# A change to a kernel

A Trainium2 kernel in raw Bass for eight cores. Each change is traced through the code before it is run; then its result is given, and at the end why.

## The inputs

From the reference program:

~~~python
D_MODEL = 2048
BATCH = 1
SEQ = 512
DEPTH = 1
CHUNK = 64
Q_BLOCK = 128
N_ATTN_HEADS = 8
ATTN_HEAD_DIM = 64
ATTN_V_DIM = 2 * ATTN_HEAD_DIM
ATTN_WIDTH = N_ATTN_HEADS * ATTN_V_DIM
CONV_WIDTH = D_MODEL - ATTN_WIDTH
CONV_GROUPS = 8
CONV_K = 3
D_FF = (8 * D_MODEL + 3 * 256 - 1) // (3 * 256) * 256
ROPE_THETA = 10000.0
EPS = 1e-6
SUBLN_EPS = 1e-5
QK_COLS = N_ATTN_HEADS * 2 * ATTN_HEAD_DIM
IN_COLS = 2 * QK_COLS + ATTN_WIDTH + 3 * CONV_WIDTH
kernel_name = "hybrid_diffattn_shortconv_block"
_drawn_inputs = setup_inputs
def setup_inputs(seed: int = 0) -> dict:
    key = jax.random.key(seed)
    ks = jax.random.split(key, 16)
    f32 = jnp.float32
    nrm = lambda k, shape, s: jax.random.normal(k, shape, f32) * s
    return {
        "x": jax.random.normal(ks[0], (BATCH, SEQ, D_MODEL), f32),
        "attn_norm_w": 1.0 + nrm(ks[1], (DEPTH, D_MODEL), 0.02),
        "w_in": nrm(ks[2], (DEPTH, D_MODEL, IN_COLS), D_MODEL ** -0.5),
        "q_norm_w": 1.0 + nrm(ks[3], (DEPTH, ATTN_HEAD_DIM), 0.02),
        "k_norm_w": 1.0 + nrm(ks[4], (DEPTH, ATTN_HEAD_DIM), 0.02),
        "lambda_q1": nrm(ks[5], (DEPTH, ATTN_HEAD_DIM), 0.1),
        "lambda_k1": nrm(ks[6], (DEPTH, ATTN_HEAD_DIM), 0.1),
        "lambda_q2": nrm(ks[7], (DEPTH, ATTN_HEAD_DIM), 0.1),
        "lambda_k2": nrm(ks[8], (DEPTH, ATTN_HEAD_DIM), 0.1),
        "subln_w": 1.0 + nrm(ks[9], (DEPTH, ATTN_V_DIM), 0.02),
        "conv_w": nrm(ks[10], (DEPTH, CONV_K, CONV_WIDTH), CONV_K ** -0.5),
        "w_out": nrm(ks[11], (DEPTH, D_MODEL, D_MODEL), D_MODEL ** -0.5),
        "ffn_norm_w": 1.0 + nrm(ks[12], (DEPTH, D_MODEL), 0.02),
        "w_gate": nrm(ks[13], (DEPTH, D_MODEL, D_FF), D_MODEL ** -0.5),
        "w_up": nrm(ks[14], (DEPTH, D_MODEL, D_FF), D_MODEL ** -0.5),
        "w_down": nrm(ks[15], (DEPTH, D_FF, D_MODEL), D_FF ** -0.5),
    }
def setup_inputs(seed=0):
    import zlib
    import numpy as np
    out = dict(_drawn_inputs(seed))
    spreads = {}
    factors = {'q_norm_w': 4.83,
     'k_norm_w': 6.155,
     'lambda_q1': 8.0,
     'lambda_k2': 3.214,
     'subln_w': 5.561,
     'ffn_norm_w': 4.991}
    for name, (base, spread) in spreads.items():
        noise = np.random.default_rng([zlib.crc32(name.encode()), seed]).standard_normal(out[name].shape)
        drawn = base * np.exp(spread * noise) if base else spread * noise
        out[name] = __import__('jax').numpy.asarray(drawn.astype(out[name].dtype))
    for name, factor in factors.items():
        out[name] = (out[name] * factor).astype(out[name].dtype)
    return out
~~~

## The kernel

This version passes the check below. Parts that the changes do not touch are left out, as marked.

~~~python
import numpy as np
import concourse.bass as bass
from concourse import mybir
F32, F32R = mybir.dt.float32, mybir.dt.float32r
ALU = mybir.AluOpType
ACT = mybir.ActivationFunctionType
AX = mybir.AxisListType
P = 128
CORES = 8
D = 2048
SEQ = 512
HEADS = 8
DK = 64
DV = 128
WIDTH = HEADS * DV
FF = 5632
CHUNK = 64
OWN = SEQ // CORES
assert OWN == CHUNK
CONV_K = 3
HALO = CONV_K - 1
CONV_ROWS = OWN + HALO
EPS = 1e-6
SUBLN_EPS = 1e-5
LAMBDA_INIT = 0.8 - 0.6 * float(np.exp(0.0))
ROPE_THETA = 10000.0
SCALE = DK ** -0.5
MASKED = -2.0 ** 100
ST = SEQ // P
KT = D // P
NB = 512
UK = 4
UNIT = UK * NB
FT = FF // P
FB = FF // NB
CT = WIDTH // P
TAPS = CONV_K * CT
COLUMNS = TAPS + 1 + 2 * KT + 1
QUAD = 32
LINE = 8 * DK
FIRST_PART = " ".join(f"K{b}.{m}" for m in range(KT // 2) for b in range(2)) + """
# ... lines 42 to 46 left out
WHERE = [(w[:2], int(w[3:])) for w in FIRST_PART.split()]
WHERE += [(f"O{b}", 2 * half + m) for half in range(2) for b in range(D // NB) for m in range(2)]
_rest = [f"{w}{j}" for j in range(FB) for w in "GU"] + [f"D{b}" for b in range(D // NB)]
WHERE += [(b, m) for b in _rest for m in range((FT if b[0] == "D" else KT) // UK)]
UNITS = len(WHERE)
def rows_of(b):
    return UK // 2 if b[0] == "K" else UK
UNIT_OF = {w: u for u, w in enumerate(WHERE)}
NUNITS, FIRST, LAST = {}, {}, {}
for _u, (_b, _m) in enumerate(WHERE):
    FIRST.setdefault(_b, _u)
    LAST[_b] = _u
    NUNITS[_b] = _m + 1
BLOCKS = [b for b in sorted(LAST, key=LAST.get) if b[0] not in "KX"]
ORDER = {b: n for n, b in enumerate(BLOCKS)}
K_END = LAST["K1"] + 1
SIDE = (6, 7)
SCORE_BANKS = (4, 5)
COMBINE_BANK = 7
X_BANKS = 4
BANK = {"Q0": 0, "Q1": 1, "C0": 2, "H0": 0, "C1": 2, "H1": 0, "B0": 2, "B1": 3, "V0": 4, "V1": 5}
HALO_BANK = {"C0": 3, "H0": 1, "C1": 3, "H1": 1}
BANK_BEFORE = {"H0": "Q1", "C1": "C0", "H1": "H0", "B0": "C1", "B1": "C1", "X0": "B1"}
_users = {}
for _b in sorted(FIRST, key=FIRST.get):
    if _b[0] in "OGUD":
        BANK[_b] = int(_b[1:]) if _b[0] == "O" else len(BANK) % 4
        if BANK[_b] in _users:
            BANK_BEFORE[_b] = _users[BANK[_b]]
        _users[BANK[_b]] = _b
STACKED = [b for b in BLOCKS]
STACK_NO = {b: n for n, b in enumerate(STACKED)}
HALO_NO = {b: n for n, b in enumerate(b for b in BLOCKS if b[0] in "CH")}
NEVER = UNITS
RING = 16
STREAM = 5
RAW_PLACES = [("ring", n, 0, NEVER) for n in range(STREAM, RING)]
RAW_PLACES += [("keys", n, 0, UNIT_OF["Q0", 3]) for n in range(2)]
RAW_PLACES += [("ring", n, K_END, NEVER) for n in range(STREAM)]
RAW_PLACES += [("rot", 1, LAST["X0"] + 1, NEVER), ("q", 0, UNIT_OF["O2", 0] + 1, NEVER)]
RAW_FULL = len(RAW_PLACES)
RAW_PLACES += [("rot", n / 2, 0, LAST["K0"] + 1 if n < 2 else K_END) for n in range(4)]
RAW_PLACES += [("ring", 4.5, 0, K_END)]
HI_PLACES = [("rot", 1, UNIT_OF["C0", 3], NEVER), ("q", 0, LAST["C1"] + 1, NEVER)]
HI_FULL = len(HI_PLACES)
HI_PLACES += [("ring", n, 0, K_END) for n in (3, 3.5, 4)]
XT = 3
XT_RAW, XT_HI = (0, 0.5, 1), (1.5, 2, 2.5)
XT_FREE = [0] * XT + [UNIT_OF["K1", m] + 1 for m in range(KT // 2 - XT)]
def slots(places, full, units):
    free, turns = [p[2] for p in places], [0] * len(places)
    slot, free_from, turn = [0] * UNITS, [0] * UNITS, [0] * UNITS
    for u in units:
        own = range(full, len(places)) if WHERE[u][0][0] == "K" else range(full)
        n = min((n for n in own if u < places[n][3]), key=lambda n: (free[n], places[n][3]))
        slot[u] = n
        free_from[u] = free[n]
        free[n] = u + 1
        turns[n] += 1
        turn[u] = turns[n]
    return slot, free_from, turn
SPLIT_UNITS = [u for u, (b, _m) in enumerate(WHERE) if b[0] in "KX"]
SPLIT_NO = {u: n for n, u in enumerate(SPLIT_UNITS)}
SLOT, SLOT_FREE, SLOT_TURN = slots(RAW_PLACES, RAW_FULL, range(UNITS))
HI_SLOT, HI_FREE, _ = slots(HI_PLACES, HI_FULL, SPLIT_UNITS)
LOADS = []
_other = sorted(range(K_END, UNITS), key=lambda u: (SLOT_FREE[u], u))
for _m in range(KT // 2):
    LOADS += [("T", _m), ("U", UNIT_OF["K0", _m]), ("U", UNIT_OF["K1", _m])]
    if _m >= 2:
        LOADS += [("U", u) for u in _other[:2]]
        del _other[:2]
    if _m >= KT // 2 - ST:
        LOADS.append(("S", _m - KT // 2 + ST))
LOADS += [("U", u) for u in _other]
BASE = 1152
Q_TURN_AT = ("C0", 3, 2)
K_TURN_AT = {("Q0", 3, 0): (0, 0), ("Q1", 2, 0): (0, 1), ("C0", 0, 2): (1, 0), ("C0", 2, 0): (1, 1)}
SCORE_AT = {("H0", 0, 1): 0, ("H0", 1, 1): 1, ("H0", 2, 1): 2, ("H0", 3, 1): 3,
            ("C1", 0, 1): 4, ("C1", 1, 1): 5, ("C1", 2, 1): 6, ("C1", 3, 1): 7}
COMBINE_AT = {("H0", 1, 2): 0, ("H0", 2, 2): 1, ("H0", 3, 2): 2, ("C1", 0, 2): 3,
              ("C1", 1, 2): 4, ("C1", 2, 2): 5, ("C1", 3, 2): 6, ("H1", 0, 2): 7}
GATED_TURN_AT = {("C1", 2, 0): 0, ("B0", 2, 0): 1}
B_TURN_AT = {("B1", 1, 0): 0, ("X0", 0, 1): 1}
ATTN_SQUARE_AT, ATTN_SUM_AT, ATTN_NORM_AT, ATTN_TURN_AT, ATTN_PLACE_AT = ("O0", 0), ("O0", 1), ("O1", 0), ("O2", 0, 0), ("O2", 0)
RESID_LOAD_AT = UNIT_OF["O0", 0]
def token_order(core):
    own = list(range(core * OWN, (core + 1) * OWN))
    halo = [(core * OWN - HALO + n) % SEQ for n in range(HALO)]
    first = own + halo
    return np.array(first + [t for t in range(SEQ) if t not in first])
def rope_tables(order):
    freq = (ROPE_THETA ** (-np.arange(0, DK, 2, dtype=np.float32) / np.float32(DK))).astype(np.float32)
    angle = order.astype(np.float32)[:, None] * freq[None, :]
    cos, sin = np.cos(angle), np.sin(angle)
    both = np.stack([np.concatenate([cos, cos], 1), np.concatenate([-sin, sin], 1)]).astype(np.float32)
    return np.ascontiguousarray(both.reshape(2, ST, P, DK).transpose(2, 0, 1, 3))
def key_mask(order, core):
    return np.where(order // CHUNK <= core, 0.0, MASKED).astype(np.float32)
def halo_keep(core):
    keep = np.ones((P, 1), np.float32)
    if core == 0:
        keep[OWN:CONV_ROWS] = 0.0
    return keep
def build(nc, x, x_t, columns, line_in, w_in, w_out, w_gate, w_up, w_down, rope_cs, out):
    K = 1024
    cursor = [BASE]
    def region(size):
        start = cursor[0]
        cursor[0] += size
        return start
    def at(name, offset, shape, dt=F32):
        return nc.alloc_sbuf_tensor_at(name, shape, dt, offset=offset)
# ... lines 160 to 164 left out
    ring = region(RING * 4 * UNIT)
# ... lines 166 to 203 left out
    gated = [at("gated0", q_area, [P, NB]), at("gated1", mixed_area, [P, NB])]
    halo_part = [at("halo_part0", bottom_area, [P, NB]), at("halo_part1", bottom_area + 2 * K, [P, NB]),
                 at("halo_part2", mixed_area, [P, NB])]
    areas = {"ring": ring, "rot": rot, "q": q_area, "keys": keys}
    def home(place):
        return areas[place[0]] + int(place[1] * 4 * UNIT)
    def size(n, full):
        return [P, UNIT if n < full else UNIT // 2]
    w_raw = [at(f"w_raw{n}", home(p), size(n, RAW_FULL)) for n, p in enumerate(RAW_PLACES)]
    w_lo = [at(f"w_lo{n}", home(p), size(n, RAW_FULL), F32R) for n, p in enumerate(RAW_PLACES)]
    w_hi = [at(f"w_hi{n}", home(p), size(n, HI_FULL), F32R) for n, p in enumerate(HI_PLACES)]
    xt_raw = [at(f"xt_raw{n}", home(("ring", i)), [P, 2, SEQ]) for n, i in enumerate(XT_RAW)]
    xt_lo = [at(f"xt_lo{n}", home(("ring", i)), [P, 2, SEQ], F32R) for n, i in enumerate(XT_RAW)]
    xt_hi = [at(f"xt_hi{n}", home(("ring", i)), [P, 2, SEQ], F32R) for n, i in enumerate(XT_HI)]
    x_nat = [at("x_nat0", soft, [P, D]), at("x_nat1", q_area, [P, D])]
    small = region(12 * K)
    at_small = [small]
    def col(name, shape):
        n = 4 * int(np.prod(shape[1:]))
        t = at(name, at_small[0], shape)
        at_small[0] += -(-n // 32) * 32
        assert at_small[0] <= small + 12 * K
        return t
    ident = col("ident", [P, P])
    ident2 = col("ident2", [P, OWN])
    ones = at("ones", b_area, [1, P])
    line = at("line", conv_area, [1, LINE + SEQ])
    sel = col("sel", [P, 2, OWN])
    mask_r = at("mask_r", at_small[0], [1, SEQ], F32R)
    at_small[0] += 4 * SEQ
    ones_r = at("ones_r", at_small[0], [1, P], F32R)
    at_small[0] += 4 * P
# ... lines 236 to 262 left out
    bank = nc.alloc_psum_tensor("bank", [P, 8, NB], F32)
    def z_bank(k):
        return bank[:, k % X_BANKS, :].rearrange("p (h q) -> p h q", q=OWN)
    LINE_BANK = 7
    sem = nc.alloc_semaphore
# ... lines 268 to 272 left out
    s_x = [sem(f"x_loaded{t}") for t in range(ST)]
    s_raw = [sem(f"w_raw_loaded{n}") for n in range(len(RAW_PLACES))]
    s_resid = sem("resid_loaded")
    s_out = sem("out_written")
    s_hi = sem("w_hi_made")
    s_lo = sem("w_lo_made")
    s_used = sem("w_unit_used")
    s_evac = sem("block_taken_out")
    s_kout = sem("keys_taken_out")
    s_bottom = sem("low_rows_copied")
    s_top = sem("row_halves_added")
    s_halo = sem("halo_parts_copied")
    s_halo_sum = sem("halo_parts_added")
    s_halo_zero = sem("halo_columns_zeroed")
    s_ident = sem("ident_steps")
    s_ident2 = sem("ident2_made")
    s_half = sem("half_power_made")
    s_tables = sem("rope_tables_made")
    s_ssq = sem("row_ssq_made")
    s_rstd = sem("row_rstd_steps")
    s_xt = [sem(f"turned_x_loaded{n}") for n in range(XT)]
    s_xt_hi = sem("turned_x_hi_made")
    s_xt_lo = sem("turned_x_lo_made")
    s_own = sem("own_made")
    s_taps = sem("taps_loaded")
    s_lam = sem("lambda_steps")
    s_lam_exp = sem("lambda_exp")
    s_coef = sem("coef_made")
    s_zero = sem("q_diag_zeroed")
    s_ksq = sem("k_squares_made")
    s_krot = sem("k_rotation_steps")
    s_kms = sem("k_mean_square_steps")
    s_krstd = sem("k_rstd_made")
    s_knorm = sem("k_normed")
    s_kturn = sem("k_turned")
# ... lines 308 to 349 left out
    WIN = {"Q": 0, "K": 2, "V": 4, "B": 6, "C": 8, "H": 10}
    SOURCE = {"O": w_out, "G": w_gate, "U": w_up, "D": w_down}
    def source(u):
        b, m = WHERE[u]
        if b[0] in WIN:
            w = w_in[WIN[b[0]] + int(b[1:])]
            n = UK // rows_of(b)
            return w[m // n][:, m % n * UNIT // n:(m % n + 1) * UNIT // n]
        if b[0] == "X":
            return x.rearrange("(t p) (m d) -> m p t d", p=P, d=NB)[m]
        return SOURCE[b[0]][int(b[1:]), m]
    def norm_col(k):
        return taps[:, TAPS + 1 + k:TAPS + 2 + k]
    def ffn_norm_cols(b):
        k = TAPS + 1 + KT + 4 * b
        return taps[:, k:k + 4].unsqueeze(2).to_broadcast([P, 4, OWN])
    def rest_of(u):
        cols = slice(0, rows_of(WHERE[u][0]) * NB)
        return w_lo[SLOT[u]][:, cols], w_raw[SLOT[u]][:, cols], w_hi[HI_SLOT[u]][:, cols].bitcast(F32)
    def halves(a):
        return a.rearrange("p (g e) -> p g e", e=DK)
    block = nc.Block()
    with block:
        @block.sync
        def _(sp):
            def load(u):
                if SLOT_FREE[u] > 0:
                    sp.wait_ge(s_used, SLOT_FREE[u])
                dst = w_raw[SLOT[u]][:, 0:rows_of(WHERE[u][0]) * NB]
                if WHERE[u][0][0] == "X":
                    dst = dst.rearrange("p (t d) -> p t d", d=NB)
                sp.dma_start(dst, source(u)).then_inc(s_raw[SLOT[u]], 16)
            def load_turned(m):
                if XT_FREE[m] > 0:
                    sp.wait_ge(s_used, XT_FREE[m])
                src = x_t[:, 2 * m * SEQ:2 * (m + 1) * SEQ].rearrange("p (k s) -> p k s", s=SEQ)
                sp.dma_start(xt_raw[m % XT][:, :, :], src).then_inc(s_xt[m % XT], 16)
            def load_rows(t):
                if t >= 2:
                    sp.wait_ge(s_ssq, t - 1)
                sp.dma_start(x_nat[t % 2][:, :], x[t * P:(t + 1) * P, :]).then_inc(s_x[t], 16)
            sp.dma_start(taps[:, :], columns).then_inc(s_taps, 16)
            for n, (kind, u) in enumerate(LOADS):
                if kind == "T":
                    load_turned(u)
                elif kind == "S":
                    load_rows(u)
                else:
                    load(u)
                if n == 0:
                    sp.dma_start(line[:, :], line_in).then_inc(s_line, 16)
                if n == 6:
                    sp.dma_start(cs[:, :, :, :], rope_cs).then_inc(s_cs, 16)
            for b in range(D // NB):
                sp.wait_ge(s_evac, ORDER[f"D{b}"] + 1)
                sp.dma_start(out[:, b * NB:(b + 1) * NB], resid[:, b * NB:(b + 1) * NB]).then_inc(s_out, 16)
            sp.wait_ge(s_out, 16 * (D // NB))
        @block.gpsimd
        def _(pool):
# ... lines 409 to 414 left out
            pool.wait_ge(s_half, 1)
            pool.wait_ge(s_taps, 16)
            pool.wait_ge(s_halo_zero, 1)
            for m in range(KT // 2):
                pool.wait_ge(s_xt[m % XT], 16 * (m // XT + 1))
                ks = slice(2 * m, 2 * m + 2)
                weight = taps[:, TAPS + 1 + 2 * m:TAPS + 3 + 2 * m].unsqueeze(2)
                pool.tensor_tensor(own_t[:, ks, :], xt_raw[m % XT][:, :, 0:OWN], weight.to_broadcast([P, 2, OWN]),
                                   ALU.mult).then_inc(s_own, 1)
                pool.tensor_tensor(halo_t[:, ks, 0:HALO], xt_raw[m % XT][:, :, OWN:CONV_ROWS], weight.to_broadcast([P, 2, HALO]),
                                   ALU.mult).then_inc(s_own, 1)
            for t in range(ST):
                r = x_rstd[:, t:t + 1]
# ... lines 428 to 437 left out
            def k_norm(b, pair):
                n = 2 * b + pair
                ts = slice(2 * pair, 2 * pair + 2)
                pool.wait_ge(s_kms, 2 * n + 2)
                pool.tensor_tensor(k_rstd[:, n % 2, :], k_rstd[:, n % 2, :], half_power[:, :], ALU.pow).then_inc(s_krstd, 1)
                pool.wait_ge(s_krot, 4 * n + 4)
                pool.wait_ge(s_krstd, n + 1)
                both = rot_a[:, b, ts, :].rearrange("p t (g e) -> p (t g) e", e=DK)
                pool.tensor_tensor(both, both, k_rstd[:, n % 2, :].unsqueeze(2).to_broadcast([P, 16, DK]),
                                   ALU.mult).then_inc(s_knorm, 1)
# ... lines 448 to 452 left out
            def convolve(b):
                g = CT // 2
                dst = conv[:, b * g:(b + 1) * g, :]
                pool.wait_ge(s_gt, 2 * b + 2)
                def tap(j):
                    return taps[:, j * CT + b * g:j * CT + (b + 1) * g].unsqueeze(2).to_broadcast([P, g, OWN])
                steps = 2 * CONV_K - 1
                pool.tensor_tensor(dst, gated_t[:, :, 0:OWN], tap(0), ALU.mult).then_inc(s_conv, 1)
                for j in range(1, CONV_K):
                    pool.wait_ge(s_conv, steps * b + 2 * j - 1)
                    pool.tensor_tensor(conv_tmp[:, :, :], gated_t[:, :, j:j + OWN], tap(j), ALU.mult).then_inc(s_conv, 1)
                    pool.wait_ge(s_conv, steps * b + 2 * j)
                    pool.tensor_tensor(dst, dst, conv_tmp[:, :, :], ALU.add).then_inc(s_conv, 1)
            for b in range(2):
                convolve(b)
# ... lines 468 to 474 left out
        def _(act):
            def hi(u):
                act.wait_ge(s_raw[SLOT[u]], 16 * SLOT_TURN[u])
                if HI_FREE[u] > 0:
                    act.wait_ge(s_used, HI_FREE[u])
                b, m = WHERE[u]
                cols = slice(0, rows_of(b) * NB)
                act.activation(w_hi[HI_SLOT[u]][:, cols], w_raw[SLOT[u]][:, cols], ACT.Copy).then_inc(s_hi, 1)
            def x_square(t):
                act.wait_ge(s_x[t], 16)
                act.activation(x_nat[t % 2][:, :], x_nat[t % 2][:, :], ACT.Square,
                               accum_out=x_ssq[:, t:t + 1]).then_inc(s_ssq, 1)
            def turned_hi(m):
                act.wait_ge(s_xt[m % XT], 16 * (m // XT + 1))
                if XT_FREE[m] > 0:
                    act.wait_ge(s_used, XT_FREE[m])
                for kk in range(2):
                    act.activation(xt_hi[m % XT][:, kk, :], xt_raw[m % XT][:, kk, :], ACT.Copy,
                                   scale=norm_col(2 * m + kk)).then_inc(s_xt_hi, 1)
            def copy_bottom(name):
                n = STACK_NO[name]
                act.wait_ge(s_used, LAST[name] + 1)
                if n >= 2:
                    act.wait_ge(s_evac, ORDER[STACKED[n - 2]] + 1)
                act.activation(bottom[:, n % 2, :], bank[OWN:P, BANK[name], :], ACT.Copy).then_inc(s_bottom, 1)
            def copy_halo(name):
                if HALO_NO[name] > 0:
                    act.wait_ge(s_halo_sum, 3 * HALO_NO[name])
                for part, q in zip(halo_part, (0, 1, 3)):
                    rows_ = slice(q * QUAD, q * QUAD + HALO)
                    act.activation(part[OWN:CONV_ROWS, :], bank[rows_, HALO_BANK[name], :], ACT.Copy).then_inc(s_halo, 1)
            def keys_out(b):
                act.wait_ge(s_used, LAST[f"K{b}"] + 1)
                if b == 0:
                    act.wait_ge(s_rstd, 2 * ST)
                for t in range(ST):
                    act.activation(rot_a[:, b, t, :], bank[:, 4 * b + t, :], ACT.Copy, scale=x_rstd[:, t:t + 1]).then_inc(s_kout, 1)
                    if t % 2 == 1:
                        k_square(b, t // 2)
            def k_square(b, pair):
                act.wait_ge(s_kout, ST * b + 2 * (pair + 1))
                if b > 0:
                    act.wait_ge(s_kms, 2 * pair + 1)
                act.activation(k_sq[pair][:, :, :], rot_a[:, b, 2 * pair:2 * pair + 2, :], ACT.Square).then_inc(s_ksq, 1)
            def k_out(b, pair):
                for n in range(2):
                    act.wait_ge(s_kturn, 2 * (2 * b + pair) + n + 1)
                    dst = k_t[:, 4 * b + 2 * n:4 * b + 2 * n + 2, pair * 2 * P:(pair + 1) * 2 * P]
                    act.activation(dst, bank[:, SIDE[n], :].rearrange("p (h s) -> p h s", h=2), ACT.Copy).then_inc(s_kt, 1)
            def q_square():
                act.wait_ge(s_evac, ORDER["Q1"] + 1)
                act.wait_ge(s_kms, 8)
                act.activation(q_sq[:, :], q_nat[:, :], ACT.Square).then_inc(s_qsq, 1)
            def q_out():
                act.wait_ge(s_qturn, 1)
                act.wait_ge(s_zero, 1)
                src = bank[:, SCORE_BANKS[0], :].rearrange("p (h s) -> p h s", s=OWN)
                for c in range(2):
                    half = slice(c * DK, (c + 1) * DK)
                    act.activation(q_diag[half, :, c * OWN:(c + 1) * OWN], src[half, :, :], ACT.Copy).then_inc(s_qd, 1)
            def exp(h):
                e = h % 2
                act.wait_ge(s_peak, 2 * h + 2)
                if h >= 2:
                    act.wait_ge(s_comb, h - 1)
                act.activation(probs[:, e, :], bank[:, SCORE_BANKS[e], :], ACT.Exp, bias=neg_peak[:, e:e + 1], scale=SCALE,
                               accum_out=total[:, e:e + 1]).then_inc(s_exp, 1)
            def a_round(half):
                heads = slice(half * HEADS // 2, (half + 1) * HEADS // 2)
                act.wait_ge(s_at, heads.stop)
                act.wait_ge(s_kturn, 4)
                act.activation(a_hi[:, :, heads, :], a_t[:, :, heads, :], ACT.Copy).then_inc(s_a_hi, 1)
            def z_out(k):
                m, kk = divmod(k, UK)
                if m >= 2:
                    act.wait_ge(s_used, UNIT_OF["V1", m - 2] + 1)
                if kk < UK - 1:
                    act.wait_ge(s_z, (UK - 1) * m + kk + 1)
                else:
                    act.wait_ge(s_used, UNIT_OF["X0", m] + 1)
                act.activation(z_t[:, k % (2 * UK), :, :], z_bank(k), ACT.Copy, scale=norm_col(k)).then_inc(s_z_out, 1)
            def o_square():
                act.wait_ge(s_evac, ORDER["V1"] + 1)
                act.activation(o_sq[:, :], o_nat[:, :], ACT.Square).then_inc(s_osq, 1)
            def resid_square(b):
                act.wait_ge(s_evac, ORDER[f"O{b}"] + 1)
                if b > 0:
                    act.wait_ge(s_rpart, b)
                act.activation(r_sq[:, :], resid[:, b * NB:(b + 1) * NB], ACT.Square,
                               accum_out=r_part[0:OWN, b:b + 1]).then_inc(s_rpart, 1)
            def silu(j):
                act.wait_ge(s_evac, ORDER[f"G{j}"] + 1)
                if j > 0:
                    act.wait_ge(s_hid, j)
                else:
                    act.wait_ge(s_frstd, 2)
                act.activation(silu_g[:, :], g_nat[:, j % 2, :], ACT.Silu, scale=r_ssq[0:OWN, :]).then_inc(s_silu, 1)
            def hid_out(j):
                act.wait_ge(s_hturn, j + 1)
                src = bank[:, SIDE[j % 2], 0:4 * OWN].rearrange("p (k s) -> p k s", s=OWN)
                act.activation(hid_t[:, 4 * j:4 * j + 4, :], src, ACT.Copy).then_inc(s_hid_t, 1)
            act.wait_ge(s_taps, 16)
            for m in range(KT // 2):
                turned_hi(m)
                hi(UNIT_OF["K0", m])
                hi(UNIT_OF["K1", m])
                if m == 0:
                    act.wait_ge(s_ones, 1)
                    act.activation(ones_r[:, :], ones[:, :], ACT.Copy).then_inc(s_ones_r, 1)
                    act.wait_ge(s_line, 16)
                    act.activation(mask_r[:, :], line[:, LINE:LINE + SEQ], ACT.Copy).then_inc(s_mask, 1)
                if m >= KT // 2 - ST:
                    x_square(m - KT // 2 + ST)
            act.wait_ge(s_lam, 2)
            act.activation(lam_exp[:, :], lam_sum[:, :], ACT.Exp).then_inc(s_lam_exp, 1)
            keys_out(0)
            keys_out(1)
            k_out(0, 0)
# ... lines 593 to 611 left out
            a_round(1)
            hi(UNIT_OF["X0", 0])
            hi(UNIT_OF["X0", 1])
            copy_bottom("H1")
            copy_halo("H1")
            copy_bottom("B0")
            copy_bottom("B1")
            for k in range(KT):
                z_out(k)
                if k == UK - 1 or k == 2 * UK - 1:
                    hi(UNIT_OF["X0", k // UK + 2])
            copy_bottom("V0")
            copy_bottom("V1")
            def take_up(v):
                b, m = WHERE[v]
                i = int(b[1:])
                last = m == NUNITS[b] - 1
                if last:
                    copy_bottom(b)
                if (b, m) == ATTN_SQUARE_AT:
                    o_square()
                if v == RESID_LOAD_AT:
                    act.wait_ge(s_used, LAST["X0"] + 1)
                    act.dma_start(resid[:, :], x[0:OWN, :]).then_inc(s_resid, 16)
                if b[0] == "O" and i > 0 and m == 2:
                    resid_square(i - 1)
                if b == "G0" and m == 0:
                    resid_square(D // NB - 1)
                if b[0] == "U" and m == 0:
                    silu(i)
                if b[0] == "G" and i > 0 and m == 1:
                    hid_out(i - 1)
                if b == "D0" and m == 1:
                    hid_out(FB - 1)
            for v in range(FIRST["O0"], UNITS):
                take_up(v)
        @block.vector
        def _(dve):
            def lo(u):
                dve.wait_ge(s_hi, SPLIT_NO[u] + 1)
                dst, src, high = rest_of(u)
                dve.tensor_tensor(dst, src, high, ALU.subtract).then_inc(s_lo, 1)
            def turned_lo(m):
                if m == 0:
                    dve.wait_ge(s_taps, 16)
                dve.wait_ge(s_own, 2 * m + 2)
                for kk in range(2):
                    k = 2 * m + kk
                    dve.wait_ge(s_xt_hi, k + 1)
                    dve.scalar_tensor_tensor(out=xt_lo[m % XT][:, kk, :], in0=xt_raw[m % XT][:, kk, :], scalar=norm_col(k),
                                             in1=xt_hi[m % XT][:, kk, :].bitcast(F32), op0=ALU.mult,
                                             op1=ALU.subtract).then_inc(s_xt_lo, 1)
            def add_bottom(dst, name):
                n = STACK_NO[name]
                dve.wait_ge(s_bottom, n + 1)
                dve.tensor_tensor(dst, bank[0:OWN, BANK[name], :], bottom[:, n % 2, :], ALU.add).then_inc(s_evac, 1)
            def sum_halo(dst, name):
                n = HALO_NO[name]
                rows_ = slice(OWN, CONV_ROWS)
                dve.wait_ge(s_halo, 3 * n + 3)
                dve.tensor_tensor(dst[rows_, :], bank[rows_, HALO_BANK[name], :], halo_part[0][rows_, :],
                                  ALU.add).then_inc(s_halo_sum, 1)
                for j in (1, 2):
                    dve.wait_ge(s_halo_sum, 3 * n + j)
                    dve.tensor_tensor(dst[rows_, :], dst[rows_, :], halo_part[j][rows_, :], ALU.add).then_inc(s_halo_sum, 1)
            def add_resid(name, step):
                n = STACK_NO[name]
                cols = resid[:, int(name[1:]) * NB:(int(name[1:]) + 1) * NB]
                dve.wait_ge(s_used, LAST[name] + 1)
                dve.tensor_tensor(cols, bank[0:OWN, BANK[name], :], cols, ALU.add).then_inc(s_res, 1)
                dve.wait_ge(s_res, step + 1)
                dve.wait_ge(s_bottom, n + 1)
                dve.tensor_tensor(cols, bottom[:, n % 2, :], cols, ALU.add).then_inc(s_evac, 1)
            def rotate(dst_a, dst_b, src, cos, sin, counter, before):
                h = DK // 2
                dve.tensor_tensor(dst_b[..., 0:h], src[..., h:DK], sin[..., 0:h], ALU.mult).then_inc(counter, 1)
                dve.tensor_tensor(dst_b[..., h:DK], src[..., 0:h], sin[..., h:DK], ALU.mult).then_inc(counter, 1)
                dve.wait_ge(counter, before + 2)
                dve.tensor_tensor(dst_a, src, cos, ALU.mult).then_inc(counter, 1)
            def k_rotate(b, pair):
                n = 2 * b + pair
                ts = slice(2 * pair, 2 * pair + 2)
                dve.wait_ge(s_ksq, n + 1)
                if n > 0:
# ... lines 696 to 723 left out
            def q_norm():
                shape = [OWN, 16, DK]
                qa = halves(q_a[:, :])
                dve.wait_ge(s_qrot, 4)
                dve.wait_ge(s_qrstd, 1)
                dve.scalar_tensor_tensor(out=qa, in0=qa, scalar=x_rstd[0:OWN, 0:1],
                                         in1=q_ssq[0:OWN, :].unsqueeze(2).to_broadcast(shape),
                                         op0=ALU.mult, op1=ALU.mult).then_inc(s_qrot, 1)
            def softmax_peak(h):
                e = h % 2
                dve.wait_ge(s_scores, h + 1)
                if h >= 2:
                    dve.wait_ge(s_exp, h - 1)
                dve.tensor_reduce(peak[:, e:e + 1], bank[:, SCORE_BANKS[e], :], AX.X, ALU.max).then_inc(s_peak, 1)
                dve.wait_ge(s_peak, 2 * h + 1)
                dve.tensor_scalar(neg_peak[:, e:e + 1], peak[:, e:e + 1], -SCALE, None, ALU.mult).then_inc(s_peak, 1)
            def softmax_share(h):
                e = h % 2
                dve.wait_ge(s_exp, h + 1)
                dve.reciprocal(share[:, e:e + 1], total[:, e:e + 1]).then_inc(s_share, 1)
                dve.wait_ge(s_share, 2 * h + 1)
                dve.tensor_tensor(share[:, e:e + 1], share[:, e:e + 1], coef[:, :], ALU.mult).then_inc(s_share, 1)
                dve.wait_ge(s_share, 2 * h + 2)
                if h >= 2:
                    dve.wait_ge(s_comb, h - 1)
                dve.tensor_scalar(sel[:, e, :], ident2[:, :], share[:, e:e + 1], None, ALU.mult).then_inc(s_sel, 1)
            def a_out(h):
                dve.wait_ge(s_comb, h + 1)
                dve.tensor_tensor(a_t[:, :, h, :], bank[:, COMBINE_BANK, 0:ST * OWN].rearrange("p (t q) -> p t q", q=OWN),
                                  x_rstd[:, :].unsqueeze(2).to_broadcast([P, ST, OWN]), ALU.mult).then_inc(s_at, 1)
            def a_rest(half):
                heads = slice(half * HEADS // 2, (half + 1) * HEADS // 2)
                dve.wait_ge(s_a_hi, half + 1)
                dve.tensor_tensor(a_lo[:, :, heads, :], a_t[:, :, heads, :], a_hi[:, :, heads, :].bitcast(F32),
                                  ALU.subtract).then_inc(s_a_lo, 1)
            def c_out(b):
                if b > 0:
                    dve.wait_ge(s_evac, ORDER["H0"] + 1)
                sum_halo(c_nat, f"C{b}")
                add_bottom(c_nat[0:OWN, :], f"C{b}")
# ... lines 764 to 775 left out
            def b_out(b):
                name = f"B{b}"
                add_bottom(b_nat[b][:, :], name)
                dve.wait_ge(s_evac, ORDER[name] + 1)
                dve.tensor_scalar(b_nat[b][:, :], b_nat[b][:, :], x_rstd[0:OWN, 0:1], None, ALU.mult).then_inc(s_bscaled, 1)
            def gated_out(b):
                g = CT // 2
                dve.wait_ge(s_gturn, b + 1)
                if b > 0:
                    dve.wait_ge(s_conv, (2 * CONV_K - 1) * b)
                src = bank[:, SIDE[0], 0:g * CONV_ROWS].rearrange("p (k s) -> p k s", s=CONV_ROWS)
                dve.tensor_copy(gated_t[:, :, HALO:CONV_ROWS], src[:, :, 0:OWN]).then_inc(s_gt, 1)
                dve.tensor_copy(gated_t[:, :, 0:HALO], src[:, :, OWN:CONV_ROWS]).then_inc(s_gt, 1)
            def gate_conv(b):
                g = CT // 2
                dve.wait_ge(s_bturn, b + 1)
                dve.wait_ge(s_conv, (2 * CONV_K - 1) * (b + 1))
                dve.tensor_tensor(mix_t[:, b * g:(b + 1) * g, :], bank[:, SIDE[1 - b], 0:g * OWN].rearrange("p (k s) -> p k s", s=OWN),
                                  conv[:, b * g:(b + 1) * g, :], ALU.mult).then_inc(s_mixed, 1)
            def attn_sum():
                dve.wait_ge(s_osq, 1)
                ins = dve.tensor_reduce(o_ssq[0:OWN, :], o_sq[:, :].rearrange("p (h e) -> p h e", e=DV), AX.X, ALU.add)
                ins.then_inc(s_oms, 1)
                dve.wait_ge(s_oms, 1)
                ins = dve.tensor_scalar(o_ssq[0:OWN, :], o_ssq[0:OWN, :], 1.0 / DV, SUBLN_EPS, ALU.mult, ALU.add)
                ins.then_inc(s_oms, 1)
            def attn_norm():
                dve.wait_ge(s_orstd, 1)
                dve.tensor_tensor(o_nat[:, :].rearrange("p (h e) -> p h e", e=DV),
                                  o_nat[:, :].rearrange("p (h e) -> p h e", e=DV),
                                  o_ssq[0:OWN, :].unsqueeze(2).to_broadcast([OWN, HEADS, DV]), ALU.mult).then_inc(s_on, 1)
            def attn_place():
                dve.wait_ge(s_oturn, 1)
                dve.tensor_scalar(mix_t[:, CT:2 * CT, :], bank[:, SIDE[0], :].rearrange("p (k s) -> p k s", s=OWN),
                                  taps[:, TAPS:TAPS + 1], 1.0 - LAMBDA_INIT, ALU.mult, ALU.mult).then_inc(s_mixed, 1)
            def fn_out(b):
                dve.wait_ge(s_fturn, b + 1)
                src = bank[:, SIDE[b % 2], 0:4 * OWN].rearrange("p (k s) -> p k s", s=OWN)
                dve.tensor_tensor(fn_t[:, 4 * b:4 * b + 4, :], src, ffn_norm_cols(b), ALU.mult).then_inc(s_fn, 1)
            def resid_ssq():
                dve.wait_ge(s_rpart, D // NB)
                dve.tensor_reduce(r_ssq[0:OWN, :], r_part[0:OWN, :], AX.X, ALU.add).then_inc(s_rsum, 1)
            def hidden(j):
                dve.wait_ge(s_evac, ORDER[f"U{j}"] + 1)
                dve.wait_ge(s_silu, j + 1)
                if j >= 2:
                    dve.wait_ge(s_hturn, j - 1)
                dve.scalar_tensor_tensor(out=hid_nat[:, j % 2, :], in0=u_nat[:, :], scalar=r_ssq[0:OWN, :],
                                         in1=silu_g[:, :], op0=ALU.mult, op1=ALU.mult).then_inc(s_hid, 1)
            def factors():
# ... lines 826 to 836 left out
                dve.tensor_reduce(lam_sum[:, :], lam_in[:, 0:4:2, :], AX.X, ALU.add).then_inc(s_lam, 1)
                dve.wait_ge(s_lam_exp, 1)
                dve.tensor_scalar(lam_exp[:, 1:2], lam_exp[:, 1:2], -LAMBDA_INIT, None, ALU.add).then_inc(s_lam, 1)
                dve.wait_ge(s_lam, 3)
                dve.tensor_tensor(coef[DK:P, :], lam_exp[DK:P, 1:2], lam_exp[DK:P, 0:1], ALU.subtract).then_inc(s_coef, 1)
                dve.wait_ge(s_coef, 2)
                dve.wait_ge(s_ident2, 2)
                dve.wait_ge(s_tables, 3)
            dve.memset(ones[:, :], 1.0).then_inc(s_ones, 1)
            dve.memset(coef[0:DK, :], 1.0).then_inc(s_coef, 1)
            dve.wait_ge(s_line_turned, 1)
            dve.tensor_copy(vectors[:, :, :], bank[:, LINE_BANK, 0:LINE].rearrange("p (n e) -> p n e", e=DK)).then_inc(s_vectors, 1)
            for m in range(KT // 2):
                turned_lo(m)
                lo(UNIT_OF["K0", m])
                lo(UNIT_OF["K1", m])
            dve.wait_ge(s_ident, 2)
            for c in range(2):
                half = slice(c * OWN, (c + 1) * OWN)
                dve.tensor_copy(ident2[half, :], ident[half, half]).then_inc(s_ident2, 1)
            dve.wait_ge(s_ssq, ST)
            dve.memset(q_diag[:, :, :], 0.0).then_inc(s_zero, 1)
            factors()
            k_rotate(0, 0)
            k_rotate(0, 1)
            add_bottom(q_nat[:, 0:NB], "Q0")
            k_rotate(1, 0)
            k_rotate(1, 1)
# ... lines 865 to 885 left out
            a_rest(1)
            lo(UNIT_OF["X0", 0])
            lo(UNIT_OF["X0", 1])
            h_out(1)
            b_out(0)
# ... lines 891 to 898 left out
            def take_up(v):
                b, m = WHERE[v]
                i = int(b[1:])
                last = m == NUNITS[b] - 1
                if (b, m) == ATTN_SUM_AT:
                    attn_sum()
                if (b, m) == ATTN_NORM_AT:
                    attn_norm()
                if (b, m) == ATTN_PLACE_AT:
                    attn_place()
                if b == "O0" and last:
                    dve.wait_ge(s_resid, 16)
                if b[0] == "O" and i > 0 and last:
                    fn_out(i - 1)
                if b[0] == "O" and last:
                    add_resid(b, i)
                if b == "G0" and m == 0:
                    resid_ssq()
                if b == "G0" and m == 2:
                    fn_out(D // NB - 1)
                if b[0] == "G" and last:
                    add_bottom(g_nat[:, i % 2, :], b)
                if b[0] == "U" and last:
                    if i > 0:
                        dve.wait_ge(s_hid, i)
                    add_bottom(u_nat[:, :], b)
                    hidden(i)
                if b[0] == "D" and last:
                    add_resid(b, D // NB + i)
            for v in range(FIRST["O0"], UNITS):
                take_up(v)
        @block.tensor
        def _(pe):
            def split(u):
                pe.wait_ge(s_lo, SPLIT_NO[u] + 1)
            def parts(u, kk):
                cols = slice(kk * NB, (kk + 1) * NB)
                return w_hi[HI_SLOT[u]][:, cols], w_lo[SLOT[u]][:, cols]
            def three(dst, rows_, k, u, kk, first, last):
                hi, lo = parts(u, kk)
                n = k // 2 % XT
                pe.matmul(dst, xt_hi[n][:, k % 2, rows_], hi, start=first, stop=False)
                pe.matmul(dst, xt_hi[n][:, k % 2, rows_], lo, start=False, stop=False)
                return pe.matmul(dst, xt_lo[n][:, k % 2, rows_], hi, start=False, stop=last)
            def all_tokens(name, m):
                u = UNIT_OF[name, m]
                split(u)
                pe.wait_ge(s_xt_lo, 2 * m + 2)
                if u == FIRST["K1"]:
                    pe.wait_ge(s_vectors, 1)
                for kk in range(rows_of(name)):
                    k = rows_of(name) * m + kk
                    for t in range(ST):
                        dst = bank[:, 4 * int(name[1:]) + t, :]
                        ins = three(dst, slice(t * P, (t + 1) * P), k, u, kk, k == 0, k == KT - 1)
                ins.then_inc(s_used, 1)
            def x_sums(name, m):
                u = UNIT_OF[name, m]
                split(u)
                if m == 0:
                    pe.wait_ge(s_a_lo, 2)
                for kk in range(UK):
                    k = UK * m + kk
                    side(name, m, kk)
                    if k >= X_BANKS:
                        pe.wait_ge(s_z_out, k - X_BANKS + 1)
                    for t in range(ST):
                        cols = slice(t * NB + kk * P, t * NB + (kk + 1) * P)
                        hi, lo = w_hi[HI_SLOT[u]][:, cols], w_lo[SLOT[u]][:, cols]
                        pe.matmul(z_bank(k), hi, a_hi[:, t, :, :], start=t == 0, stop=False)
                        pe.matmul(z_bank(k), hi, a_lo[:, t, :, :], start=False, stop=False)
                        ins = pe.matmul(z_bank(k), lo, a_hi[:, t, :, :], start=False, stop=t == ST - 1)
                    ins.then_inc(s_z if kk < UK - 1 else s_used, 1)
            def values(name, m):
                u = UNIT_OF[name, m]
                b = int(name[1:])
                pe.wait_ge(s_raw[SLOT[u]], 16 * SLOT_TURN[u])
                if m == 0:
                    pe.wait_ge(s_exp, HEADS)
                for kk in range(0, UK, 2):
# ... lines 979 to 982 left out
                    for n in range(HEADS // 2):
                        for j in range(2):
                            cols = slice((kk + j) * NB + n * DV, (kk + j) * NB + (n + 1) * DV)
                            dst = bank[j * OWN:(j + 1) * OWN, BANK[name], n * DV:(n + 1) * DV]
                            ins = pe.matmul(dst, z_t[:, (k + j) % (2 * UK), b * HEADS // 2 + n, :], w_raw[SLOT[u]][:, cols],
                                            start=k == 0 and n == 0, stop=k == KT - 2 and n == HEADS // 2 - 1)
                ins.then_inc(s_used, 1)
            def conv_rows(name, m):
                u = UNIT_OF[name, m]
                pe.wait_ge(s_raw[SLOT[u]], 16 * SLOT_TURN[u])
                for kk in range(UK):
                    side(name, m, kk)
# ... lines 995 to 997 left out
                for kk in range(UK):
                    k = UK * m + kk
                    dst = bank[kk * QUAD:(kk + 1) * QUAD, HALO_BANK[name], :]
                    ins = pe.matmul(dst, halo_t[:, k, :], w_raw[SLOT[u]][:, kk * NB:(kk + 1) * NB], start=m == 0,
                                    stop=m == KT // UK - 1)
                ins.then_inc(s_used, 1)
            def two_halves(name, m, operand):
                u = UNIT_OF[name, m]
                pe.wait_ge(s_raw[SLOT[u]], 16 * SLOT_TURN[u])
                last = UK * NUNITS[name] - 1
                for kk in range(UK):
                    side(name, m, kk)
                    k = UK * m + kk
                    dst = bank[k % 2 * OWN:(k % 2 + 1) * OWN, BANK[name], :]
                    ins = pe.matmul(dst, operand[:, k, :], w_raw[SLOT[u]][:, kk * NB:(kk + 1) * NB],
                                    start=k < 2, stop=k >= last - 1)
                ins.then_inc(s_used, 1)
            def k_turn(b, pair):
                n = 2 * b + pair
# ... lines 1017 to 1028 left out
            def q_turn():
                pe.wait_ge(s_qrot, 5)
                for h in range(HEADS):
                    ins = pe.transpose(bank[:, SCORE_BANKS[0], h * OWN:(h + 1) * OWN], q_a[:, h * DV:(h + 1) * DV],
                                       ident[0:OWN, 0:OWN])
                ins.then_inc(s_qturn, 1)
# ... lines 1035 to 1045 left out
            def combine(h):
                pe.wait_ge(s_sel, h + 1)
                if h > 0:
                    pe.wait_ge(s_at, h)
                for t in range(ST):
                    ins = pe.matmul(bank[:, COMBINE_BANK, t * OWN:(t + 1) * OWN], probs[:, h % 2, t * P:(t + 1) * P],
                                    sel[:, h % 2, :], start=True, stop=True)
                ins.then_inc(s_comb, 1)
            def attn_turn():
                pe.wait_ge(s_on, 1)
                pe.wait_ge(s_mixed, 2)
                for h in range(HEADS):
                    ins = pe.transpose(bank[:, SIDE[0], h * OWN:(h + 1) * OWN], o_nat[:, h * DV:(h + 1) * DV],
                                       ident[0:OWN, 0:OWN])
                ins.then_inc(s_oturn, 1)
# ... lines 1061 to 1116 left out
            def broadcast_line():
                pe.wait_ge(s_ones, 1)
                pe.wait_ge(s_line, 16)
                pe.matmul(bank[:, LINE_BANK, 0:LINE], ones[:, :], line[:, 0:LINE],
                          start=True, stop=True).then_inc(s_line_turned, 1)
            pe.wait_ge(s_ident, 2)
            for u in range(UNITS):
# ... lines 1124 to 1140 left out
                elif name[0] in "QB":
                    if u == FIRST["Q0"]:
                        pe.wait_ge(s_own, KT)
                    two_halves(name, m, own_t)
                elif name[0] == "O":
                    if m == 0:
                        pe.wait_ge(s_z_out, KT)
                    pe.wait_ge(s_mixed, (1, 2, 3, 3)[m])
                    if i > 0 and m == 3:
# ... lines 1150 to 1165 left out
def blocked(w, columns=NB):
    r, c = w.shape
    w = w.reshape(r // (UK * P), UK, P, c // columns, columns)
    return np.ascontiguousarray(w.transpose(3, 0, 2, 1, 4)).reshape(c // columns, r // (UK * P), P, UK * columns)
def turned(rows):
    return np.ascontiguousarray(rows.T.reshape(KT, P, SEQ).transpose(1, 0, 2)).reshape(P, KT * SEQ)
def kernel(x, attn_norm_w, w_in, q_norm_w, k_norm_w, lambda_q1, lambda_k1, lambda_q2, lambda_k2, subln_w,
# ... lines 1173 to 1187 left out
    for core in range(CORES):
# ... lines 1189 to 1195 left out
    args = [nc.dram_tensor(f"in_{name}", a.shape, mybir.dt.from_np(a.dtype), kind="ExternalInput").ap()
            for name, a in maps[0].items()]
    args.append(nc.dram_tensor("out", (OWN, D), F32, kind="ExternalOutput").ap())
# ... lines 1199 to 1203 left out
~~~

## The check

Each version is built for the chip and then run in the instruction-level simulator with its race detector on. The run must end, and the outputs must be finite and agree with the reference within bounds. A version can fail by a data race, a semaphore race, a deadlock, NaN or inf, wrong values, a read of memory that it has not written, or a refusal by the build. The simulator fills memory that was never written with NaN and refuses most reads of bytes that still belong to an earlier tile.

## Change 1, to the kernel above

~~~diff
--- before.py
+++ after.py
@@ -81,17 +81,17 @@
 RING = 16
 STREAM = 5
 RAW_PLACES = [("ring", n, 0, NEVER) for n in range(STREAM, RING)]
+RAW_PLACES += [("ring", 3, 0, NEVER)]
 RAW_PLACES += [("keys", n, 0, UNIT_OF["Q0", 3]) for n in range(2)]
-RAW_PLACES += [("ring", n, K_END, NEVER) for n in range(STREAM)]
+RAW_PLACES += [("ring", n, K_END, NEVER) for n in range(STREAM) if n != 3]
 RAW_PLACES += [("rot", 1, LAST["X0"] + 1, NEVER), ("q", 0, UNIT_OF["O2", 0] + 1, NEVER)]
 RAW_FULL = len(RAW_PLACES)
 RAW_PLACES += [("rot", n / 2, 0, LAST["K0"] + 1 if n < 2 else K_END) for n in range(4)]
-RAW_PLACES += [("ring", 4.5, 0, K_END)]
+RAW_PLACES += [("ring", n, 0, K_END) for n in (4, 4.5)]
 HI_PLACES = [("rot", 1, UNIT_OF["C0", 3], NEVER), ("q", 0, LAST["C1"] + 1, NEVER)]
 HI_FULL = len(HI_PLACES)
-HI_PLACES += [("ring", n, 0, K_END) for n in (3, 3.5, 4)]
 XT = 3
-XT_RAW, XT_HI = (0, 0.5, 1), (1.5, 2, 2.5)
+XT_RAW, XT_WEIGHTED = (0, 0.5, 1), (1.5, 2, 2.5)
 XT_FREE = [0] * XT + [UNIT_OF["K1", m] + 1 for m in range(KT // 2 - XT)]
 def slots(places, full, units):
     free, turns = [p[2] for p in places], [0] * len(places)
@@ -105,7 +105,7 @@
         turns[n] += 1
         turn[u] = turns[n]
     return slot, free_from, turn
-SPLIT_UNITS = [u for u, (b, _m) in enumerate(WHERE) if b[0] in "KX"]
+SPLIT_UNITS = [u for u, (b, _m) in enumerate(WHERE) if b[0] == "X"]
 SPLIT_NO = {u: n for n, u in enumerate(SPLIT_UNITS)}
 SLOT, SLOT_FREE, SLOT_TURN = slots(RAW_PLACES, RAW_FULL, range(UNITS))
 HI_SLOT, HI_FREE, _ = slots(HI_PLACES, HI_FULL, SPLIT_UNITS)
@@ -213,8 +213,7 @@
     w_lo = [at(f"w_lo{n}", home(p), size(n, RAW_FULL), F32R) for n, p in enumerate(RAW_PLACES)]
     w_hi = [at(f"w_hi{n}", home(p), size(n, HI_FULL), F32R) for n, p in enumerate(HI_PLACES)]
     xt_raw = [at(f"xt_raw{n}", home(("ring", i)), [P, 2, SEQ]) for n, i in enumerate(XT_RAW)]
-    xt_lo = [at(f"xt_lo{n}", home(("ring", i)), [P, 2, SEQ], F32R) for n, i in enumerate(XT_RAW)]
-    xt_hi = [at(f"xt_hi{n}", home(("ring", i)), [P, 2, SEQ], F32R) for n, i in enumerate(XT_HI)]
+    xt = [at(f"xt{n}", home(("ring", i)), [P, 2, SEQ]) for n, i in enumerate(XT_WEIGHTED)]
     x_nat = [at("x_nat0", soft, [P, D]), at("x_nat1", q_area, [P, D])]
     small = region(12 * K)
     at_small = [small]
@@ -291,8 +290,7 @@
     s_ssq = sem("row_ssq_made")
     s_rstd = sem("row_rstd_steps")
     s_xt = [sem(f"turned_x_loaded{n}") for n in range(XT)]
-    s_xt_hi = sem("turned_x_hi_made")
-    s_xt_lo = sem("turned_x_lo_made")
+    s_xt_weighted = sem("turned_x_weighted")
     s_own = sem("own_made")
     s_taps = sem("taps_loaded")
     s_lam = sem("lambda_steps")
@@ -375,13 +373,17 @@
             def load(u):
                 if SLOT_FREE[u] > 0:
                     sp.wait_ge(s_used, SLOT_FREE[u])
+                area, n = RAW_PLACES[SLOT[u]][0:2]
+                if area == "ring" and n <= max(XT_RAW) and SLOT_TURN[u] == 1:
+                    sp.wait_ge(s_own, KT)
                 dst = w_raw[SLOT[u]][:, 0:rows_of(WHERE[u][0]) * NB]
                 if WHERE[u][0][0] == "X":
                     dst = dst.rearrange("p (t d) -> p t d", d=NB)
                 sp.dma_start(dst, source(u)).then_inc(s_raw[SLOT[u]], 16)
             def load_turned(m):
-                if XT_FREE[m] > 0:
-                    sp.wait_ge(s_used, XT_FREE[m])
+                if m >= XT:
+                    sp.wait_ge(s_xt_weighted, 2 * (m - XT) + 2)
+                    sp.wait_ge(s_own, 2 * (m - XT) + 2)
                 src = x_t[:, 2 * m * SEQ:2 * (m + 1) * SEQ].rearrange("p (k s) -> p k s", s=SEQ)
                 sp.dma_start(xt_raw[m % XT][:, :, :], src).then_inc(s_xt[m % XT], 16)
             def load_rows(t):
@@ -484,13 +486,13 @@
                 act.wait_ge(s_x[t], 16)
                 act.activation(x_nat[t % 2][:, :], x_nat[t % 2][:, :], ACT.Square,
                                accum_out=x_ssq[:, t:t + 1]).then_inc(s_ssq, 1)
-            def turned_hi(m):
+            def turned_weighted(m):
                 act.wait_ge(s_xt[m % XT], 16 * (m // XT + 1))
                 if XT_FREE[m] > 0:
                     act.wait_ge(s_used, XT_FREE[m])
                 for kk in range(2):
-                    act.activation(xt_hi[m % XT][:, kk, :], xt_raw[m % XT][:, kk, :], ACT.Copy,
-                                   scale=norm_col(2 * m + kk)).then_inc(s_xt_hi, 1)
+                    act.activation(xt[m % XT][:, kk, :], xt_raw[m % XT][:, kk, :], ACT.Copy,
+                                   scale=norm_col(2 * m + kk)).then_inc(s_xt_weighted, 1)
             def copy_bottom(name):
                 n = STACK_NO[name]
                 act.wait_ge(s_used, LAST[name] + 1)
@@ -575,9 +577,7 @@
                 act.activation(hid_t[:, 4 * j:4 * j + 4, :], src, ACT.Copy).then_inc(s_hid_t, 1)
             act.wait_ge(s_taps, 16)
             for m in range(KT // 2):
-                turned_hi(m)
-                hi(UNIT_OF["K0", m])
-                hi(UNIT_OF["K1", m])
+                turned_weighted(m)
                 if m == 0:
                     act.wait_ge(s_ones, 1)
                     act.activation(ones_r[:, :], ones[:, :], ACT.Copy).then_inc(s_ones_r, 1)
@@ -651,16 +651,6 @@
                 dve.wait_ge(s_hi, SPLIT_NO[u] + 1)
                 dst, src, high = rest_of(u)
                 dve.tensor_tensor(dst, src, high, ALU.subtract).then_inc(s_lo, 1)
-            def turned_lo(m):
-                if m == 0:
-                    dve.wait_ge(s_taps, 16)
-                dve.wait_ge(s_own, 2 * m + 2)
-                for kk in range(2):
-                    k = 2 * m + kk
-                    dve.wait_ge(s_xt_hi, k + 1)
-                    dve.scalar_tensor_tensor(out=xt_lo[m % XT][:, kk, :], in0=xt_raw[m % XT][:, kk, :], scalar=norm_col(k),
-                                             in1=xt_hi[m % XT][:, kk, :].bitcast(F32), op0=ALU.mult,
-                                             op1=ALU.subtract).then_inc(s_xt_lo, 1)
             def add_bottom(dst, name):
                 n = STACK_NO[name]
                 dve.wait_ge(s_bottom, n + 1)
@@ -846,10 +836,6 @@
             dve.memset(coef[0:DK, :], 1.0).then_inc(s_coef, 1)
             dve.wait_ge(s_line_turned, 1)
             dve.tensor_copy(vectors[:, :, :], bank[:, LINE_BANK, 0:LINE].rearrange("p (n e) -> p n e", e=DK)).then_inc(s_vectors, 1)
-            for m in range(KT // 2):
-                turned_lo(m)
-                lo(UNIT_OF["K0", m])
-                lo(UNIT_OF["K1", m])
             dve.wait_ge(s_ident, 2)
             for c in range(2):
                 half = slice(c * OWN, (c + 1) * OWN)
@@ -931,26 +917,17 @@
         def _(pe):
             def split(u):
                 pe.wait_ge(s_lo, SPLIT_NO[u] + 1)
-            def parts(u, kk):
-                cols = slice(kk * NB, (kk + 1) * NB)
-                return w_hi[HI_SLOT[u]][:, cols], w_lo[SLOT[u]][:, cols]
-            def three(dst, rows_, k, u, kk, first, last):
-                hi, lo = parts(u, kk)
-                n = k // 2 % XT
-                pe.matmul(dst, xt_hi[n][:, k % 2, rows_], hi, start=first, stop=False)
-                pe.matmul(dst, xt_hi[n][:, k % 2, rows_], lo, start=False, stop=False)
-                return pe.matmul(dst, xt_lo[n][:, k % 2, rows_], hi, start=False, stop=last)
             def all_tokens(name, m):
                 u = UNIT_OF[name, m]
-                split(u)
-                pe.wait_ge(s_xt_lo, 2 * m + 2)
+                pe.wait_ge(s_raw[SLOT[u]], 16 * SLOT_TURN[u])
+                pe.wait_ge(s_xt_weighted, 2 * m + 2)
                 if u == FIRST["K1"]:
                     pe.wait_ge(s_vectors, 1)
                 for kk in range(rows_of(name)):
                     k = rows_of(name) * m + kk
                     for t in range(ST):
-                        dst = bank[:, 4 * int(name[1:]) + t, :]
-                        ins = three(dst, slice(t * P, (t + 1) * P), k, u, kk, k == 0, k == KT - 1)
+                        ins = pe.matmul(bank[:, 4 * int(name[1:]) + t, :], xt[m % XT][:, kk, t * P:(t + 1) * P],
+                                        w_raw[SLOT[u]][:, kk * NB:(kk + 1) * NB], start=k == 0, stop=k == KT - 1)
                 ins.then_inc(s_used, 1)
             def x_sums(name, m):
                 u = UNIT_OF[name, m]
~~~

### Trace

1. The diff, hunk by hunk.
 - Places: ring 3 becomes a full raw place from 0. Ring 4 becomes two halves (4, 4.5) for K units. The three K entries of `HI_PLACES` go, and `XT_HI` is renamed `XT_WEIGHTED`.
 - `SPLIT_UNITS` keeps only X units.
 - Buffers: `xt_hi` and `xt_lo` are replaced by F32 `xt` at ring 1.5, 2, 2.5.
 - Semaphores: `s_xt_hi` and `s_xt_lo` are replaced by `s_xt_weighted`.
 - SP: `load` gains a wait on `s_own`. `load_turned` waits on `s_xt_weighted` and `s_own` instead of `s_used`.
 - ACT: `turned_weighted` replaces `turned_hi`, and the K `hi` calls go.
 - DVE: `turned_lo` and its loop go.
 - PE: `parts` and `three` go. `all_tokens` does one matmul per (k, t) from `xt` and `w_raw`.

2. Layout. A ring place is 4*2048 = 8192 bytes, and `[P, 2, SEQ]` F32 is 4096 bytes, half a place. Raw x occupies 0 to 1.5, weighted x 1.5 to 3, ring 3 to 4 is a raw place, and ring 4 to 5 holds two K halves. The old residents of ring 3 to 4.5 were the K `w_hi` halves, whose entries are removed. No printed allocation overlaps ring 3 early. Total size is unchanged, since these are all homes inside existing areas.

3. K slots, run by hand. `FIRST_PART` begins K0.0, K1.0, ..., K1.7, so the K units are u = 0..15, `LAST["K0"]` = 14 and `K_END` = 16. The six half places are rot 0 and 0.5 (until 15), and rot 1, 1.5, ring 4 and 4.5 (until 16).
 - u=0,1 take rot 0, 0.5, and u=2..5 take the other four.
 - u=6 reuses rot 0 with free=1, and u=7 rot 0.5 with free=2. u=8..11 follow on the other four, and u=12,13 return to rot 0, 0.5.
 - u=14 takes rot 1 (free 9). For u=15 the test `u < places[n][3]` bars rot 0 and 0.5, and it takes rot 1.5 (free 10).
 
 Does `keys_out(0)` overwrite a live K slot? It writes the first half of `rot_a` after `act.wait_ge(s_used, LAST["K0"] + 1)` = 15, and u=15 is not there. `keys_out(1)` waits for 16. Closed.

4. Can ring 4 as a full place meet the halves? Its start is `K_END`, so its first load waits `s_used` >= 16, after every K matmul. PE itself waited for each half's DMA. Closed.

5. The raw x slot: who reads before it is overwritten? ACT and Pool do; DVE no longer does.
 - T3 goes to slot 0 and waits `s_xt_weighted` >= 2*(3-3)+2 = 2 and `s_own` >= 2. ACT posts two per m and Pool two per m (`own_t`, `halo_t`), so both readers of m=0 are finished.
 - T7 goes to slot 1, with both waits at 10, that is m=0..4 complete. 4 % 3 = 1, the right slot.
 - `s_xt[0]`: T3 starts only after ACT passed 16, so counts 16, 32, 48 come from separate DMAs and no wait is met by the wrong one.

6. The weighted slot: `turned_weighted(m)` waits `XT_FREE[m]`. For m=3 it is `UNIT_OF["K1", 0] + 1` = 2, and for m=7 `UNIT_OF["K1", 4] + 1` = 10. Both K0 and K1 of m-3 are then through PE. PE reads after `s_xt_weighted` >= 2m+2, which is both rows of m. Closed in both directions.

7. After the K part, ring 0 and 1 are given to raw loads. Old ordering of the Pool reads went through DVE's `s_own` wait, now removed. PE no longer implies Pool: is Pool possibly still reading x for m=7? The new line `sp.wait_ge(s_own, KT)` applies when n <= 1 and `SLOT_TURN[u] == 1`; KT = 16 = 2*8 is the total. m=7 lies in slot 1 (ring 0.5), m=6 in slot 0, m=5 in ring 1, all covered by places 0 and 1. ACT's reads are ordered through PE's wait and `s_used` >= 16. Place 2 holds only weighted x, read by PE. Closed.

8. Deadlock. In `LOADS`, the m=2..7 groups each take two other units, 12 in all. Free-at-0 full places now number 11 + 1 + 2 = 14, so these 12 have no `s_used` wait and none touches ring 0 or 1. Later loads are sorted by free count; any unit below a load's count F has a smaller free count and precedes it.
 T3 now needs Pool's `s_own` 2, which needs `s_half`, `s_taps` and `s_halo_zero`. Before, T3 needed `s_used` 2, which needed `s_xt_lo`, which needed the same `s_own` 2, so nothing earlier is demanded. S2 waits `s_ssq` 1, posted by ACT at m=4 after data already issued; S3 waits 2, from m=5. No cycle.

9. DVE without its loop. It now reaches `dve.wait_ge(s_ident, 2)` and the `ident2` copies earlier, but `q_diag` still sits behind `s_ssq` >= 4, the last read of the x rows. Removing `s_taps` from DVE: its later reads of `taps` (`attn_place`, `fn_out`) follow ACT's `s_ssq`, and ACT waited `s_taps` 16 first. The body of `factors` is partly left out, so its early reads cannot all be checked. `vectors` still precedes PE's K1 through `s_vectors`, which keeps bank 7 ordered.

10. X units. `SPLIT_NO` is 0..3; ACT calls `hi` and DVE calls `lo` only for X, so `s_hi` and `s_lo` count 1..4 and `split` waits 1..4. `HI_FULL` equals the list length, and X uses `range(full)` as needed. The changed slot assignment still obeys each place's start and end.

11. Operands. `xt` and `w_raw` are both F32, a 128-column stationary slice and 512 moving columns; each output is one 2 KiB bank. `start=k == 0` comes once for each of the eight banks, `stop` at k=15. The Trainium skill's PSUM page says a `first_mm` clears the whole bank's bits on the 32-partition quadrants that the matmul writes; one group per bank means no partial sum is lost. The result is the full product x*w, no less exact than the three-term split. Half places have 1024 columns, and kk = 0, 1 reads exactly these.

12. Remaining names: no printed line uses `xt_hi`, `xt_lo`, `three` or `parts` any more. Lists sized by `RAW_PLACES` grow from 25 to 26, while one semaphore name disappears, so the total is level.

13. Weighing. No fault was found. The riskiest access is the first raw load onto ring 0 and 1 beside Pool's reads of x, closed by `sp.wait_ge(s_own, KT)`; the reload of turned x is closed by its two waits. What remains open is only the left-out lines. The forecast is that the version passes.

Verdict before the run: it passes the check (chance of passing: 92 in 100).

### Result

The version passed the check. It also gave the right result on a Trainium2 chip.

## Why change 1 passed

A near version failed with a data race:

~~~text
RaceCondition: Single-core race (core 0)
WRITE(w_raw14_98) without proper synchronization with prior op READ(xt_raw0_138) which is Pool instruction #21, but this WRITE is only synchronized with Pool instructions through #18. The current op is SDMA packets on HWDGE queue of SP (qSPDynamicHW) engines 0,1,2,3,4,5,6,7,8,9,10,11,12,13,14,15 (#45 on engine 0).
Prior Instruction I-642 :  PL TensorTensor out=[dt.float32@own_t_43_set+768:[[1024, 128], [1, 128]]] in=[dt.float32@xt_raw0_138_set:[[1024, 128], [512, 2], [1, 64]], dt.float32@taps_157_set+37:[[58, 128], [1, 2], [0, 64]]] op=AluOpType.mult  update:S[own_made]++1
[cut]
~~~

From that version to this one:

~~~diff
--- before.py
+++ after.py
@@ -374,4 +374,7 @@
                 if SLOT_FREE[u] > 0:
                     sp.wait_ge(s_used, SLOT_FREE[u])
+                area, n = RAW_PLACES[SLOT[u]][0:2]
+                if area == "ring" and n <= max(XT_RAW) and SLOT_TURN[u] == 1:
+                    sp.wait_ge(s_own, KT)
                 dst = w_raw[SLOT[u]][:, 0:rows_of(WHERE[u][0]) * NB]
                 if WHERE[u][0][0] == "X":
~~~

The weakest place is the first load onto ring places 0 and 1 after the K part. Pool reads raw x there into `own_t` and `halo_t`. Previously DVE's `turned_lo` waited `s_own` before making `s_xt_lo`, so PE's `s_used` count implied that Pool was done. With that block removed, PE's K units wait for `s_raw` and `s_xt_weighted` (and, once, `s_vectors`), and `s_used` >= 16 no longer implies that Pool has read x for m = 5 to 7.

The line that keeps it right is `sp.wait_ge(s_own, KT)`: 16 counts, two for each of eight m.

The near version lacks it. `w_raw14` is place 14, ring 0 (11 + 1 + 2 entries come before it), the home of `xt_raw0`. `own_t+768` is k = 12, so m = 6, Pool #21. The last order SP had was T7's `s_own` wait of 2*(7-3)+2 = 10, which is m = 0 to 4, matching "only synchronized with Pool instructions through #18". The rule comes from the code and the message: a buffer's writer must be ordered, directly or through another engine, after the last read of every reader.

The trace in hindsight. Step 7 decided it: it named the lost DVE link and the `s_own` wait that replaces it. The recount agrees: T7 waits at 10, 14 full places are free from 0, and raw places grow from 25 to 26. Step 8 leans on the left-out order after K, and step 3 takes the extent of `rot_a`, whose declaration is not printed. The pass settles, for the simulator's check, the doubt in step 9 about the early reads in `factors`; the chip run gave the right result by itself.

To carry over. When a change removes an engine's stage between a buffer's readers and its next writer, list the waits that stage carried. Check that the writer still waits, directly or through another engine, for the final count of each remaining reader.
